# A change to a kernel

A Trainium2 kernel in raw Bass. Each change is traced through the code before it is run; then its result is given, and at the end why.

## The inputs

From the reference program:

~~~python
D_MODEL = 1024
BATCH = 1
SEQ = 1024
DEPTH = 1
DEC_BATCH = 8
DEC_SEQ = 4
PAST_LEN = 8192
PAGE_SIZE = 128
GROUP_DIM = 64
W_A = 6 * GROUP_DIM
W_B = 4 * GROUP_DIM
W_C = 6 * GROUP_DIM
D_MIX = W_A + W_B + W_C
D_IN = 2 * W_A + W_B + 3 * W_C
CONV_A_WIDTH = 31
CONV_A_HIST = CONV_A_WIDTH - 1
POOL_WINDOWS = (2, 4, 8, 16)
POOL_GROUP = W_B // len(POOL_WINDOWS)
POOL_HIST = max(POOL_WINDOWS) - 1
CONV_C_WIDTH = 3
CONV_C_HIST = CONV_C_WIDTH - 1
N_EXPERT_GROUPS = 4
EXPERTS_PER_GROUP = 4
N_EXPERTS = N_EXPERT_GROUPS * EXPERTS_PER_GROUP
TOP_K = 2
D_EXPERT = 512
LN_EPS = 1e-5
DEEPNORM_ALPHA = (2 * DEPTH) ** 0.25
DEEPNORM_BETA = (8 * DEPTH) ** -0.25
kernel_name = 'hybrid_conv_pool_shortconv_hiermoe_step'
_drawn_inputs = setup_inputs
def setup_inputs(seed: int = 0) -> dict:
    key = jax.random.key(seed)
    ks = jax.random.split(key, 32)
    f = jnp.float32
    nrm = lambda k, shape, s: jax.random.normal(k, shape, f) * s
    L = DEPTH
    return {
        'x_prompt': nrm(ks[0], (BATCH, SEQ, D_MODEL), 1.0),
        'x_sample': nrm(ks[1], (DEC_BATCH, DEC_SEQ, D_MODEL), 1.0),
        'state_conv_a': nrm(ks[2], (L, DEC_BATCH, CONV_A_HIST, W_A), 0.5),
        'state_pool_b': nrm(ks[3], (L, DEC_BATCH, POOL_HIST, W_B), 1.0),
        'state_conv_c': nrm(ks[4], (L, DEC_BATCH, CONV_C_HIST, W_C), 0.5),
        'w_in': nrm(ks[5], (L, D_MODEL, D_IN), D_MODEL ** -0.5),
        'b_in': nrm(ks[6], (L, D_IN), 0.02),
        'conv_a_w': nrm(ks[7], (L, CONV_A_WIDTH, W_A), CONV_A_WIDTH ** -0.5),
        'conv_a_b': nrm(ks[8], (L, W_A), 0.02),
        'ln_a_g': 1.0 + nrm(ks[9], (L, W_A), 0.02),
        'ln_a_b': nrm(ks[10], (L, W_A), 0.02),
        'w_pool': nrm(ks[11], (L, len(POOL_WINDOWS), POOL_GROUP, POOL_GROUP), POOL_GROUP ** -0.5),
        'pool_scale': 1.0 + nrm(ks[12], (L, W_B), 0.1),
        'conv_c_w': nrm(ks[13], (L, CONV_C_WIDTH, W_C), CONV_C_WIDTH ** -0.5),
        'w_out': nrm(ks[14], (L, D_MIX, D_MODEL), DEEPNORM_BETA * D_MIX ** -0.5),
        'b_out': nrm(ks[15], (L, D_MODEL), 0.02),
        'ln1_g': 1.0 + nrm(ks[16], (L, D_MODEL), 0.02),
        'ln1_b': nrm(ks[17], (L, D_MODEL), 0.02),
        'w_router_group': nrm(ks[18], (L, D_MODEL, N_EXPERT_GROUPS), D_MODEL ** -0.5),
        'b_router_group': nrm(ks[19], (L, N_EXPERT_GROUPS), 0.01),
        'w_router_expert': nrm(ks[20], (L, D_MODEL, N_EXPERTS), D_MODEL ** -0.5),
        'b_router_expert': nrm(ks[21], (L, N_EXPERTS), 0.01),
        'w_gate': nrm(ks[22], (L, N_EXPERTS, D_MODEL, D_EXPERT), D_MODEL ** -0.5),
        'w_up': nrm(ks[23], (L, N_EXPERTS, D_MODEL, D_EXPERT), D_MODEL ** -0.5),
        'w_down': nrm(ks[24], (L, N_EXPERTS, D_EXPERT, D_MODEL), DEEPNORM_BETA * D_EXPERT ** -0.5),
        'ln2_g': 1.0 + nrm(ks[25], (L, D_MODEL), 0.02),
        'ln2_b': nrm(ks[26], (L, D_MODEL), 0.02),
    }
def setup_inputs(seed=0):
    import zlib
    import numpy as np
    out = dict(_drawn_inputs(seed))
    spreads = {}
    factors = {'conv_a_b': 4.577,
     'ln_a_g': 20.035,
     'ln_a_b': 41.254,
     'b_out': 11.719,
     'b_router_group': 22.072,
     'b_router_expert': 20.41,
     'ln2_g': 21.992,
     'ln2_b': 21.958,
     'pool_scale': 3.786,
     'state_conv_c': 2.714}
    for name, (base, spread) in spreads.items():
        noise = np.random.default_rng([zlib.crc32(name.encode()), seed]).standard_normal(out[name].shape)
        drawn = base * np.exp(spread * noise) if base else spread * noise
        out[name] = __import__('jax').numpy.asarray(drawn.astype(out[name].dtype))
    for name, factor in factors.items():
        out[name] = (out[name] * factor).astype(out[name].dtype)
    return out
~~~

## The kernel

This version passes the check below. Parts that the changes do not touch are left out, as marked.

~~~python
from contextlib import ExitStack
import concourse.bass as bass
from concourse import mybir
F32 = mybir.dt.float32
F32R = mybir.dt.float32r
BF16 = mybir.dt.bfloat16
I32 = mybir.dt.int32
U32 = mybir.dt.uint32
ALU = mybir.AluOpType
ACT = mybir.ActivationFunctionType
AX = mybir.AxisListType.X
ds = bass.ds
P = 128
D = 1024
SEQ, DECB, DECT = 1024, 8, 4
NS = DECB * DECT
TOK = SEQ + NS
KD = D // P
NT = (TOK + P - 1) // P
# ... lines 20 to 22 left out
CA, CB, CC = WA // P, WB // P, WC // P
# ... lines 24 to 29 left out
NE = NG * EPG
F = 512
# ... lines 32 to 35 left out
MAXT = (2 * TOK + NE * (P - 1)) // P
NTAB = MAXT + 4
# ... lines 38 to 47 left out
OFF_BC = 4 * 2 * D
# ... lines 49 to 56 left out
def build(nc, x_prompt, x_sample, st_a, st_b, st_c, w_in, b_in, conv_a_w, conv_a_b, ln_a_g, ln_a_b,
# ... lines 58 to 65 left out
    with ExitStack() as ctx:
        def sb(name, shape, dt):
            return ctx.enter_context(nc.sbuf_tensor(name, shape, dt))
        sems = {}
        def S(name):
            if name not in sems:
                sems[name] = ctx.enter_context(nc.semaphore(name))
            return sems[name]
        BIG = sb("BIG", [P, 2 * KD * TOK], F32R)
        WD = sb("WD", [P, 2 * KF * D], F32R)
        TH = sb("TH", [P, 3 * D], F32R)
        RAW = sb("RAW", [P, RAWW], F32)
        MIX = sb("MIX", [P, KD * TOK], F32)
# ... lines 79 to 85 stand in the diff
            a = col[0]
            col[0] += n
            assert col[0] <= 912
            return C[:, a:a + n]
        ident, ones = const(P), const(P)
        wpool = const(CB * P)
# ... lines 92 to 95 left out
        epsc, zc = const(1), const(1)
        def pcol(block):
            return pcB[:, block:block + 1] if isinstance(block, int) else pcB[:, ds(block, 1)]
        COL_CB, COL_G, COL_B, COL_PS, COL_CW = NCH, NCH + 3, NCH + 6, NCH + 9, NCH + 11
# ... lines 100 to 125 left out
        def mx(n):
            a = moff[0]
            moff[0] += n
            assert moff[0] <= KD * TOK
            return MIX[:, a:a + n]
        def bank(b, n=512, rows=P):
            return PS[0:rows, b, 0:n]
        def rows_of(i):
            return P if i < NT - 1 else TOK - (NT - 1) * P
# ... lines 135 to 137 left out
        mv = [wpool[:, 192 + 18 * q:194 + 18 * q] for q in range(3)]
        sd = [wpool[:, 194 + 18 * q:195 + 18 * q] for q in range(3)]
        rstd = [wpool[:, 195 + 18 * q:196 + 18 * q] for q in range(3)]
        nmr = [wpool[:, 196 + 18 * q:197 + 18 * q] for q in range(3)]
        def pairs_of(n):
            return mx(n).bitcast(BF16).rearrange("p (i w) -> p i w", w=2)
        ig, igf = (mx(P // 2).bitcast(BF16) for _ in range(2))
# ... lines 145 to 157 left out
        ntf, inc, exc, ci, ci2 = (mx(NE) for _ in range(5))
# ... lines 159 to 170 left out
        table = mx(NTAB).bitcast(U32)
        idxc = mx(1).bitcast(U32)
        gate_rows, gate_part = (mx(NT * NE).rearrange("p (i e) -> p i e", i=NT) for _ in range(2))
        gates = mx(NE * NTAB)
# ... lines 175 to 177 left out
        own_at = [mx(1) for _ in range(2)]
        own_mark = mx(1)
        epso, warm = mx(1), mx(1)
        carrier = mx(8)
        xg, yrow, hid = F2[:, 0:D], F2[:, TOK:TOK + D], F2[:, 2 * TOK:2 * TOK + F]
        x1c = [RAW[:, i * D:(i + 1) * D] for i in range(8)] + [RAW[:, OFF_BC:OFF_BC + D]]
        own_rows = [MIX[:, i * D:(i + 1) * D] for i in range(2)]
        bc_g2, bc_b2 = RAW[:, OFF_BC + D:OFF_BC + 2 * D], RAW[:, OFF_BC + 2 * D:OFF_BC + 3 * D]
# ... lines 186 to 211 left out
        def conv_steps(eng, c):
# ... lines 213 to 222 left out
            for j in range(TAPS):
                w = pcA[:, j * CA + c:j * CA + c + 1]
                ins_ = (aP[:, c, j:j + 512], aP[:, c, j + 512:j + SEQ])
                for h in range(2):
# ... lines 227 to 235 left out
                    if j == 1 and h == 1:
                        tail = mix[:, c, SEQ:]
                        eng.wait_ge(S("sample_taps"), DECT * (c + 1))
                        eng.tensor_reduce(tail.rearrange("p (b t) -> p t b", b=DECB), sample_prod, AX, ALU.add
                                          ).then_inc(S("sample_conv"), 1)
                    if j == 2 and h == 1:
                        eng.wait_ge(S("sample_conv"), 2 * c + 1)
                        eng.tensor_scalar(tail, tail, pcol(COL_CB + c), None, ALU.add).then_inc(S("sample_conv"), 1)
# ... lines 244 to 259 stand in the diff
            return (i * P + rows_of(i) - 1) // GRP
        N_U, N_C, N_BG = 2 * CA, 2 * CA + CB, 2 * CA + CB + 2 * CC
        def wait_lo(eng, e, u):
            eng.wait_ge(S("unit_lo"), 6 * e + u + 1)
        def lo_unit(eng, e, u):
            _h, l = unit_parts(u)
            eng.wait_ge(S("unit_hi"), 6 * e + u + 1)
            eng.tensor_tensor(by_row(u, l), raw_rows(u), by_row(u, unit_parts(u)[0].bitcast(F32)), ALU.subtract
# ... lines 268 to 276 left out
                return unit[u].rearrange("p (s k f) -> p k s f", s=2, k=2)
            return unit_raw(u)
        def by_row(u, part):
# ... lines 280 to 286 stand in the diff
                first, last = bounds or first_last(eng, e)
                with eng.If(first < last):
                    with eng.Fori(first, last) as t:
                        tile(t, e, False)
                tile(last, e, splits)
            if tile_bounds is not None:
# ... lines 293 to 310 stand in the diff
                    src = w[0, ds(e, 1)].rearrange("a (p k) f -> p (a k) f", p=P)[:, 2 * u:2 * u + 2, :]
                    sp.dma_start(unit[u][:, h * D:(h + 1) * D].rearrange("p (k f) -> p k f", k=2), src
                                 ).then_inc(S(f"unit_raw{u}"), 16)
            else:
                v = u - 4
                src = w_down[0, ds(e, 1), v * 2 * P:(v + 1) * 2 * P, :].rearrange("a (p k) n -> p (a k) n", k=2)
                sp.dma_start(unit_raw(u), src).then_inc(S(f"unit_raw{u}"), 16)
# ... lines 318 to 328 left out
        def _(sp):
# ... lines 330 to 332 left out
            def load_w(n, q, block_):
                src = w_in[0, :, ds(block_ * P, P)].rearrange("(k p) m -> p k m", p=P)
# ... lines 335 to 341 left out
            at = 0
# ... lines 343 to 434 left out
                        sp.dma_start(gate_dram[0:SEQ, :].rearrange("(i p) e -> p i e", p=P), gate_rows[:, 0:NT - 1, :]
                                     ).then_inc(S("gates_stored"), 16)
                        sp.dma_start(gate_dram[SEQ:TOK, :], gate_rows[0:NS, NT - 1, :]).then_inc(S("gates_stored"), 16)
# ... lines 438 to 447 stand in the diff
                    M = rows_of(i)
# ... lines 449 to 461 stand in the diff
        @block.gpsimd
        def _(pool):
# ... lines 464 to 466 left out
            own(pool.memset(ident, 0.0))
# ... lines 468 to 578 left out
            def index(t):
                pool.tensor_copy(idxc, table[:, ds(t, 1)]).then_inc(S("index_copied"), 1)
            own2(pool.memset(gate_stage, 0.0))
            def gather(t):
                pool.wait_ge(S("index_copied"), t)
                pool.wait_ge(S("gates_in"), t)
                pool.tensor_tensor(carrier[:, 0:1], epsc, epsc, ALU.add)
                gather_rows()
                gather_gates()
# ... lines 588 to 595 left out
            def keep_gates(t):
                pool.tensor_copy(gates[:, ds(t * NE, NE)], gate_stage).then_inc(S("gates_in"), 1)
# ... lines 598 to 604 left out
            pool.wait_ge(S("gate_rows_in"), 16)
            keep_gates(0)
            pool.wait_ge(S("index_copied"), 1)
            pool.wait_ge(S("xe_turned"), 1)
            pool.wait_ge(S("gates_in"), 1)
            gather_rows()
            gather_gates()
            pool.wait_ge(S("rows_in"), 32)
# ... lines 613 to 621 stand in the diff
            def own_sums(h):
                pool.indirect_dma_start(own_rows[h], None, acc_dram,
                                        bass.IndirectOffsetOnAxis(ap=own_at[h].bitcast(U32), axis=0),
                                        bounds_check=TOK - 1, oob_is_err=False).then_inc(S("own_rows_in"), 16)
            def store_own(h):
                pool.indirect_dma_start(yp, bass.IndirectOffsetOnAxis(ap=own_at[h].bitcast(U32), axis=0), own_rows[h], None,
                                        bounds_check=EARLY * P - 1, oob_is_err=False).then_inc(S("own_stored"), 16)
            def scatter(t):
                pool.tensor_copy(scat, table[:, ds(t, 1)]).then_inc(S("scatter_index"), 1)
                pool.wait_ge(S("scatter_index"), t + 1)
                pool.wait_ge(S("y_copied"), t + 2)
                pool.tensor_tensor(carrier[:, 3:4], epsc, epsc, ALU.add)
# ... lines 634 to 646 stand in the diff
                pool.wait_ge(S("y_stored"), 16 * t + 16)
                pool.tensor_tensor(carrier[:, 2:3], epsc, epsc, ALU.add).then_inc(S("sums_ready"), 1)
                pool.wait_ge(S("sums_ready"), 1)
                pool.wait_ge(S("own_index"), 2)
# ... lines 651 to 701 stand in the diff
                pool.wait_ge(S("y_stored"), 16 * t + 16)
                scatter(t)
                pool.wait_ge(S("rows_in"), 16 * t + 48)
# ... lines 705 to 711 stand in the diff
                act.wait_ge(S(f"win_raw{q}"), 16 * ((n - q) // 2 + 1) if isinstance(n, int) else (n - q) * 8 + 16)
                act.activation(win[:, q, 0], wraw[q].rearrange("p (k m) -> p k m", k=KD), ACT.Copy
# ... lines 714 to 724 left out
            def evacuate(n, q, col_, func, dst_p, dst_s):
# ... lines 726 to 730 left out
                act.activation(dst_s, bank(3 * q + 2, GRP)[:, LASTP:].rearrange("p (b t) -> p b t", b=DECB),
                               func, bias=b).then_inc(S("projected"), 1)
# ... lines 733 to 802 left out
            def pool_outs(g):
                for c in range(CB):
                    misc_ready(act, f"p{c}{g}")
                    act.activation(mix[:, CA + c, g * GRP:(g + 1) * GRP], bank(MB[f"p{c}{g}"], GRP), ACT.Copy,
                                   scale=pcol(COL_PS + c)).then_inc(S("pool_out"), 1)
# ... lines 808 to 903 left out
            def xe_hi(t):
                act.wait_ge(S("xe_turned"), t + 1)
                act.activation(xe[:, 0], PS[:, 2:4, :].rearrange("p b (k m) -> p (b k) m", k=4), ACT.Copy
                               ).then_inc(S("xe_hi"), 1)
            for h, sem in enumerate(("half_turned", "xe_turned")):
                act.wait_ge(S(sem), 1)
                act.activation(xe[:, 0, 4 * h:4 * h + 4], bank(2 + h).rearrange("p (k m) -> p k m", k=4), ACT.Copy
                               ).then_inc(S("half_hi" if h == 0 else "xe_hi"), 1)
            def y_copy(t, e):
                act.wait_ge(S("unit_used"), 6 * t + 6)
                act.wait_ge(S("y_stored"), 16 * t + 16)
                act.wait_ge(S("gates_in"), t + 1)
# ... lines 916 to 931 stand in the diff
                    for u in (0, 1):
                        act.wait_ge(S("unit_used"), 6 * t + u + 1)
                        hi_unit(e + 1, u)
                he_hi(t, 0)
                silu(t, 1)
                xe_hi(t + 1)
                he_hi(t, 1)
# ... lines 939 to 947 left out
            def silu(t, h):
                if h == 0:
                    act.wait_ge(S("first_half"), t + 1)
                else:
                    act.wait_ge(S("unit_used"), 6 * t + 4)
                act.activation(hid[:, h * 256:(h + 1) * 256], bank(h)[:, 0:256], ACT.Silu).then_inc(S("silu_done"), 1)
            def he_hi(t, h):
                act.wait_ge(S("hid_turned"), 2 * t + h + 1)
                act.activation(he[:, 0, 2 * h:2 * h + 2, :],
                               bank(4)[:, h * 256:(h + 1) * 256].rearrange("p (k m) -> p k m", k=2), ACT.Copy
# ... lines 958 to 1010 stand in the diff
            for c in range(CB):
                for h in range(2):
# ... lines 1013 to 1082 left out
            def stats(i, r, sem):
                q, M = i % 2, r.shape[0]
                for h in range(2):
                    dve.bn_stats(bn[q][0:M, h], r[:, h * 512:(h + 1) * 512]).then_inc(S("bn_steps" + sem), 1)
                dve.wait_ge(S("bn_steps" + sem), 2 * (i + 1))
                dve.bn_aggr(mv[q][0:M], bn[q][0:M].rearrange("p h s -> p (h s)")).then_inc(S("stats" + sem), 1)
# ... lines 1089 to 1091 left out
                dve.reciprocal(rstd[q][0:M], sd[q][0:M]).then_inc(S("norm" + sem), 1)
                dve.wait_ge(S("norm" + sem), 2 * i + 1)
                dve.scalar_tensor_tensor(nmr[q][0:M], mv[q][0:M, 0:1], -1.0, rstd[q][0:M], ALU.mult, ALU.mult
                                         ).then_inc(S("norm" + sem), 1)
# ... lines 1096 to 1225 left out
            def xe_lo(t):
                dve.wait_ge(S("xe_hi"), t + 1)
                dve.tensor_tensor(xe[:, 1], PS[:, 2:4, :].rearrange("p b (k m) -> p (b k) m", k=4),
                                  xe[:, 0].bitcast(F32), ALU.subtract).then_inc(S("xe_lo"), 1)
            for h, sem in enumerate(("half_hi", "xe_hi")):
                dve.wait_ge(S(sem), 1)
                ins = dve.tensor_tensor(xe[:, 1, 4 * h:4 * h + 4], bank(2 + h).rearrange("p (k m) -> p k m", k=4),
                                        xe[:, 0, 4 * h:4 * h + 4].bitcast(F32), ALU.subtract)
            ins.then_inc(S("xe_lo"), 1)
            dve.wait_ge(S("table_sum"), 1)
# ... lines 1236 to 1241 stand in the diff
            dve.tensor_copy(idxc, table[:, 1:2]).then_inc(S("index_copied"), 1)
            for u in range(1, 6):
# ... lines 1244 to 1276 stand in the diff
                dve.tensor_copy(own_mark, epsc)
                dve.bn_aggr(mv[2], bn[2].rearrange("p h s -> p (h s)")).then_inc(S("own_stats"), 1)
            def own_scales(j):
                dve.wait_ge(S("own_dev"), j + 1)
                dve.reciprocal(rstd[2], sd[2]).then_inc(S("own_scales"), 1)
                dve.wait_ge(S("own_scales"), 2 * j + 1)
                dve.tensor_scalar(nmr[2], mv[2][:, 0:1], rstd[2], -1.0, ALU.mult, ALU.mult
                                  ).then_inc(S("own_scales"), 1)
            def hidden(t, h):
                dve.wait_ge(S("silu_done"), 2 * t + h + 1)
                v = hid[:, h * 256:(h + 1) * 256]
                dve.tensor_tensor(v, v, bank(h)[:, 256:512], ALU.mult).then_inc(S("hidden"), 1)
            def he_lo(t, h):
                dve.wait_ge(S("he_hi"), 2 * t + h + 1)
                dve.tensor_tensor(he[:, 1, 2 * h:2 * h + 2, :],
                                  bank(4)[:, h * 256:(h + 1) * 256].rearrange("p (k m) -> p k m", k=2),
                                  he[:, 0, 2 * h:2 * h + 2, :].bitcast(F32), ALU.subtract).then_inc(S("he_lo"), 1)
            def tile(t, e, last):
                hidden(t, 0)
                if last:
                    lo_unit(dve, e + 1, 0)
                he_lo(t, 0)
                hidden(t, 1)
                if last:
                    lo_unit(dve, e + 1, 1)
                he_lo(t, 1)
                xe_lo(t + 1)
# ... lines 1304 to 1373 stand in the diff
                return pe.transpose(out, in_, ident[0:n, 0:n])
            spin = C[:, 0:2 * P].bitcast(BF16)
            def keep_warm(n, b):
                for _ in range(n):
                    pe.matmul(bank(b), spin[:, 2 * P:3 * P], spin, start=True, stop=True, skip_group_check=True)
# ... lines 1379 to 1572 left out
            for i in range(NT - 1):
                n = NT - 1 - i
                pe.matmul(rk.rearrange("p (i e) -> p i e", i=NT)[:, i + 1:, :], TRI[:, 1, :],
                          Mb[:, i:i + 1, :].to_broadcast((P, n, NE)), start=False, stop=(i == NT - 2),
                          skip_group_check=True)
# ... lines 1578 to 1589 left out
            def turn_xe(t):
                pe.wait_ge(S("rows_in"), 16 * t + 16)
                for c in range(KD):
                    mm = turn(bank(2 + c // 4)[:, (c % 4) * P:(c % 4 + 1) * P], xg[:, c:D:KD], P)
                mm.then_inc(S("xe_turned"), 1)
# ... lines 1595 to 1605 left out
            bounds = first_last(pe, 0)
# ... lines 1607 to 1613 left out
            def tile(t, e, last, added=None):
# ... lines 1615 to 1637 left out
                for c in range(KF):
# ... lines 1639 to 1642 left out
                    if c % 2 == 1:
                        mm.then_inc(S("unit_used"), 1)
                    if c == 0:
                        pe.wait_ge(S("hidden"), 2 * t + 2)
                        turn_hid(1)
                    if c == 1:
                        pe.wait_ge(S("he_lo"), 2 * t + 2)
# ... lines 1650 to 1669 stand in the diff
        "ln2_g", "ln2_b"]
_OUTS = [(1, SEQ, D), (DECB, DECT, D), (1, 1, HA, WA), (1, DECB, HA, WA), (1, 1, HB, WB), (1, DECB, HB, WB),
         (1, 1, HC, WC), (1, DECB, HC, WC)]
# ... lines 1673 to 1688 left out
~~~

## The check

Each version is built for the chip and then run in the instruction-level simulator with its race detector on. The run must end, and the outputs must be finite and agree with the reference within bounds. A version can fail by a data race, a semaphore race, a deadlock, NaN or inf, wrong values, a read of memory that it has not written, or a refusal by the build. The simulator fills memory that was never written with NaN and refuses most reads of bytes that still belong to an earlier tile. The race detector takes semaphore waits and drains, with what follows from them, as order. Queue order serves between TensorE's matmuls and transposes, except in the row-tile case below; on another engine it does not order a compute instruction's write after an earlier compute instruction's read, whatever the distance. It also counts as data races, when nothing orders them, two engines on one PSUM bank and 32-partition quadrant, reads included; two matmuls from different row tiles of one tiling mode into one bank and quadrant; and two Pool instructions in which different Q7 cores both read or both write the same 16 partitions, the cores being counted from each operand's start partition. A wait on an engine's compute instruction covers its earlier compute instructions. Most reads of SBUF or PSUM bytes last written under another tensor's name are refused, padding included.

## Change 1, to the kernel above

~~~diff
--- before.py
+++ after.py
@@ -79,7 +79,7 @@
         F2 = sb("F2", [P, 4 * TOK], F32)
         C = sb("C", [P, 912], F32)
         TRI = sb("TRI", [P, 2, P], BF16)
-        NTI = sb("NTI", [P, 2 * NE], I32)
+        NTI = sb("NTI", [P, 2 * NE + 1], I32)
         PS = ctx.enter_context(nc.psum_tensor("PS", [P, 8, 512], F32))
         col = [0]
         def const(n):
@@ -244,16 +244,41 @@
         def out_bank(i, h):
             return ((3, 7), (0, 1))[i % 2][h]
         EARLY = 6
-        NORMS = list(range(EARLY)) + [NT] + list(range(EARLY, NT))
+        LATE = list(range(EARLY, NT))
+        NORMS = list(range(EARLY)) + [NT] + LATE
+        OWN0 = EARLY
+        POOL_SCALES = (0, 2)
+        SCALED = [k for k in range(NT + 1) if k not in POOL_SCALES]
         def norm_rows(k):
             return P if NORMS[k] == NT else rows_of(NORMS[k])
         def norm_row(k):
             return (own_rows[0] if NORMS[k] == NT else x1c[NORMS[k]])[0:norm_rows(k)]
+        def halves(a):
+            return a.rearrange("p (b n) -> p b n", b=2)
+        LATE_BANKS = [slice(4, 8, 3), slice(0, 2), slice(5, 7)]
+        def late_sum(j):
+            return PS[0:rows_of(LATE[j]), LATE_BANKS[j], :]
         def normed(k):
-            return PS[0:norm_rows(k), 2:4, :].rearrange("p b n -> p (b n)")
+            if k > OWN0:
+                return late_sum(k - OWN0 - 1)
+            if k in POOL_SCALES:
+                return halves(norm_row(k))
+            b = 0 if k in (4, 6) else 2
+            return PS[0:norm_rows(k), b:b + 2, :]
+        def norm_source(k):
+            return late_sum(k - OWN0 - 1) if k > OWN0 else halves(norm_row(k))
+        def scaled_before(k):
+            return SCALED.index(k) + 1
         own_gate = mx(1)
         y_sum = PS[:, 5:7, :].rearrange("p b n -> p (b n)")
         own_normed = PS[:, 2:4, :].rearrange("p b n -> p (b n)")
+        late_col = mx(1)
+        late_hot = [MIX[:, 2 * D + j * P:2 * D + (j + 1) * P] for j in range(len(LATE))]
+        tbn = [wpool[:, 18 * q:18 * q + 12].rearrange("p (h s) -> p h s", h=2) for q in range(4)]
+        tmv = [wpool[:, 18 * q + 12:18 * q + 14] for q in range(4)]
+        tsd = [wpool[:, 18 * q + 14:18 * q + 15] for q in range(4)]
+        trstd = [wpool[:, 18 * q + 15:18 * q + 16] for q in range(4)]
+        tnmr = [wpool[:, 18 * q + 16:18 * q + 17] for q in range(4)]
         def x_bank(i):
             return 2 + 2 * (i % 3)
         def group_of(i):
@@ -280,7 +305,7 @@
             return part.rearrange("p k (s f) -> p k s f", s=2) if u < 4 else part
         def first_last(eng, e):
             return [eng.value_load(NTI[0:1, ds(e + h * NE, 1)], min_val=0, max_val=MAXT - 1) for h in range(2)]
-        def expert_tiles(eng, tile_bounds, tile, last_first, last_second, last_alone, last_further, last_norms):
+        def expert_tiles(eng, tile_bounds, tile, last_first, last_second, last_alone):
             if tile_bounds is None:
                 eng.wait_ge(S("counts_ready"), 2)
             def one(e, splits, bounds=None):
@@ -293,18 +318,18 @@
                 one(0, True, tile_bounds)
             with eng.Fori(0 if tile_bounds is None else 1, NE - 1) as e:
                 one(e, True)
+            eng.wait_ge(S("table_ready"), 2)
             first, last = first_last(eng, NE - 1)
-            last_first(first)
-            with eng.If(last < first + 1):
-                last_alone(first)
+            tail = eng.value_load(NTI[0:1, 2 * NE:2 * NE + 1], min_val=0, max_val=MAXT - 1)
+            with eng.If(first < tail):
+                with eng.Fori(first, tail) as t:
+                    tile(t, NE - 1, False)
+            last_first(tail)
+            with eng.If(last < tail + 1):
+                last_alone(tail)
             with eng.Else():
-                last_second(nc.s_assert_within(first + 1, 1, MAXT - 1, skip_runtime_bounds_check_because=
-                                               "first + 1 is at most the expert's last tile"))
-                with eng.If(first + 1 < last):
-                    with eng.Fori(1, last - first) as j:
-                        last_further(nc.s_assert_within(first + 1 + j, 1, MAXT - 1, skip_runtime_bounds_check_because=
-                                                        "first + 1 + j is at most the expert's last tile"), j)
-            last_norms(last)
+                last_second(nc.s_assert_within(tail + 1, 1, MAXT - 1, skip_runtime_bounds_check_because=
+                                               "tail + 1 is the expert's last tile"))
         def load_unit(sp, e, u):
             if u < 4:
                 for h, w in enumerate((w_gate, w_up)):
@@ -438,10 +463,10 @@
             load_expert(1)
             with sp.Fori(2, NE) as e:
                 load_expert(e)
-            for u in range(6):
-                wait_lo(sp, NE - 1, u)
             sp.dma_start(bc_g2, ln2_g[0:1, :].to_broadcast((P, D))).then_inc(S("ln2_rows"), 16)
             sp.dma_start(bc_b2, ln2_b[0:1, :].to_broadcast((P, D))).then_inc(S("ln2_rows"), 16)
+            for u in range(3):
+                wait_lo(sp, NE - 1, u)
             sp.wait_ge(S("sums_ready"), 1)
             def load_sums(tiles):
                 for i in tiles:
@@ -449,13 +474,14 @@
                     sp.dma_start(x1c[i][0:M], acc_dram[i * P:i * P + M, :]).then_inc(S(f"tile_loaded{i}"), 16)
             load_sums(range(EARLY))
             for k, i in enumerate(NORMS):
-                if k == EARLY:
-                    sp.wait_ge(S("last_summed"), 1)
-                    load_sums(range(EARLY, NT))
                 if i < NT:
                     sp.wait_ge(S("out_ready"), k + 1)
                     sp.dma_start(ys if i == NT - 1 else yp[i * P:(i + 1) * P, :], x1c[i][0:rows_of(i)]
                                  ).then_inc(S("early_stored" if i < EARLY else "stored"), 16)
+                if k == 0:
+                    wait_lo(sp, NE - 1, 3)
+                    sp.wait_ge(S("sums_ready"), 2)
+                    load_sums(LATE)
             sp.wait_ge(S("early_stored"), 16 * EARLY)
             sp.wait_ge(S("stored"), 16 * (NT - EARLY))
             sp.wait_ge(S("own_stored"), 32)
@@ -613,9 +639,16 @@
             pool.wait_ge(S("gate_rows_in"), 32)
             keep_gates(1)
             index(2)
+            def scale_rows(k):
+                r = norm_row(k)
+                pool.wait_ge(S("out_normed"), k + 1)
+                pool.tensor_tensor(r, r, bc_g2, ALU.mult).then_inc(S("pool_scaled"), 1)
             def add_shift(k):
                 M, r = norm_rows(k), norm_row(k)
-                pool.wait_ge(S("out_scaled"), k + 1)
+                if k in POOL_SCALES:
+                    pool.wait_ge(S("pool_scaled"), POOL_SCALES.index(k) + 1)
+                else:
+                    pool.wait_ge(S("out_scaled"), scaled_before(k))
                 pool.tensor_tensor(r, r, bc_b2[0:M], ALU.add).then_inc(S("out_ready"), 1)
             def own_index(t, h):
                 pool.tensor_copy(own_at[h].bitcast(U32), table[:, ds(t, 1)]).then_inc(S("own_index"), 1)
@@ -634,13 +667,6 @@
                 pool.indirect_dma_start(acc_dram, bass.IndirectOffsetOnAxis(ap=scat, axis=0), yrow, None,
                                         bounds_check=TOK - 1, oob_is_err=False, compute_op=ALU.add
                                         ).then_inc(S("y_stored"), 16)
-            def next_rows(t):
-                pool.wait_ge(S("xe_turned"), t + 2)
-                gather(t + 2)
-                pool.wait_ge(S("rows_in"), 16 * t + 48)
-                pool.wait_ge(S("gate_rows_in"), 16 * t + 48)
-                keep_gates(t + 2)
-                index(t + 3)
             def last_first(t):
                 own_index(t, 0)
                 own_index(t + 1, 1)
@@ -651,51 +677,33 @@
                 wait_lo(pool, NE - 1, 4)
                 own_sums(0)
                 own_sums(1)
-                next_rows(t)
                 pool.wait_ge(S("ln2_rows"), 32)
                 pool.wait_ge(S("own_rows_in"), 32)
                 for i in range(EARLY):
                     pool.wait_ge(S(f"tile_loaded{i}"), 32)
-                scatter(t)
+            def early_rows(first, end):
+                for k in range(first, end):
+                    if k in POOL_SCALES:
+                        scale_rows(k)
+                    add_shift(k)
+            def own_rows_out():
+                pool.wait_ge(S("early_stored"), 16 * EARLY)
+                pool.wait_ge(S("out_ready"), OWN0 + 1)
+                store_own(0)
             def last_second(t):
-                for k in range(EARLY - 2):
-                    add_shift(k)
+                scatter(t - 1)
+                early_rows(0, 2)
                 pool.wait_ge(S("y_stored"), 16 * t + 16)
-                pool.tensor_tensor(carrier[:, 7:8], epsc, epsc, ALU.add)
-                scatter(t)
-                for k in range(EARLY - 2, EARLY + 1):
-                    add_shift(k)
-                pool.wait_ge(S("early_stored"), 16 * EARLY)
-                pool.wait_ge(S("out_ready"), EARLY + 1)
-                store_own(0)
-                pool.wait_ge(S("own_scaled"), 1)
-                pool.tensor_tensor(own_rows[1], own_rows[1], bc_b2, ALU.add).then_inc(S("own_ready"), 1)
+                pool.tensor_tensor(carrier[:, 7:8], epsc, epsc, ALU.add).then_inc(S("sums_ready"), 1)
+                early_rows(2, OWN0 + 1)
+                own_rows_out()
                 pool.wait_ge(S("own_ready"), 1)
                 store_own(1)
             def last_alone(t):
-                for k in range(EARLY + 1):
-                    add_shift(k)
-                pool.wait_ge(S("early_stored"), 16 * EARLY)
-                pool.wait_ge(S("out_ready"), EARLY + 1)
-                store_own(0)
+                pool.tensor_tensor(carrier[:, 7:8], epsc, epsc, ALU.add).then_inc(S("sums_ready"), 1)
+                early_rows(0, OWN0 + 1)
+                own_rows_out()
                 store_own(1)
-            def last_further(t, j):
-                pool.wait_ge(S("own_stored"), 16 * j + 16)
-                pool.tensor_tensor(carrier[:, 4:5], epsc, epsc, ALU.add)
-                pool.tensor_copy(own_at[1].bitcast(U32), table[:, ds(t, 1)]).then_inc(S("own_index"), 1)
-                pool.wait_ge(S("own_index"), j + 2)
-                pool.wait_ge(S("y_stored"), 16 * t + 16)
-                pool.tensor_tensor(carrier[:, 2:3], epsc, epsc, ALU.add)
-                own_sums(1)
-                next_rows(t - 1)
-                pool.wait_ge(S("own_rows_in"), 16 * j + 32)
-                pool.tensor_tensor(carrier[:, 5:6], epsc, epsc, ALU.add)
-                scatter(t)
-                pool.wait_ge(S("own_ready"), j + 1)
-                pool.tensor_tensor(carrier[:, 6:7], epsc, epsc, ALU.add)
-                store_own(1)
-            def last_norms(last):
-                add_shift(EARLY + 1)
             def tile(t, e, last):
                 pool.wait_ge(S("xe_turned"), t + 2)
                 gather(t + 2)
@@ -705,7 +713,7 @@
                 pool.wait_ge(S("gate_rows_in"), 16 * t + 48)
                 keep_gates(t + 2)
                 index(t + 3)
-            expert_tiles(pool, None, tile, last_first, last_second, last_alone, last_further, last_norms)
+            expert_tiles(pool, None, tile, last_first, last_second, last_alone)
         @block.scalar
         def _(act):
             def win_hi(n, q):
@@ -916,16 +924,24 @@
                 act.activation(yrow, PS[:, 5:7, :].rearrange("p b n -> p (b n)"), ACT.Copy,
                                scale=gates[:, ds(t * NE + e, 1)]).then_inc(S("y_copied"), 1)
             def dev(k):
-                q, M = k % 2, norm_rows(k)
+                q, M = k % 4, norm_rows(k)
                 act.wait_ge(S("stats2"), k + 1)
-                act.activation(sd[q][0:M], mv[q][0:M, 1:2], ACT.Sqrt, bias=epso[0:M]).then_inc(S("stdev2"), 1)
+                act.activation(tsd[q][0:M], tmv[q][0:M, 1:2], ACT.Sqrt, bias=epso[0:M]).then_inc(S("stdev2"), 1)
             def norm(k):
-                q, M = k % 2, norm_rows(k)
+                q, M = k % 4, norm_rows(k)
                 act.wait_ge(S("norm2"), 2 * (k + 1))
-                if k >= 1:
-                    act.wait_ge(S("out_scaled"), k)
-                act.activation(normed(k), norm_row(k), ACT.Identity, bias=nmr[q][0:M], scale=rstd[q][0:M]
+                if k in (3, 5, 6):
+                    act.wait_ge(S("out_scaled"), scaled_before({3: 1, 5: 3, 6: 4}[k]))
+                act.activation(normed(k), norm_source(k), ACT.Identity, bias=tnmr[q][0:M], scale=trstd[q][0:M]
                                ).then_inc(S("out_normed"), 1)
+            def y_halves(t, e):
+                gate = gates[:, ds(t * NE + e, 1)]
+                act.wait_ge(S("unit_used"), 6 * t + 6)
+                act.wait_ge(S("y_stored"), 16 * t + 16)
+                act.wait_ge(S("gates_in"), t + 1)
+                act.activation(yrow[:, 512:], bank(6), ACT.Copy, scale=gate).then_inc(S("y_copied"), 1)
+                act.wait_ge(S("own_added"), 2)
+                act.activation(yrow[:, 0:512], bank(5), ACT.Copy, scale=gate).then_inc(S("y_copied"), 1)
             def tile(t, e, last):
                 silu(t, 0)
                 if last:
@@ -958,53 +974,43 @@
                                ).then_inc(S("he_hi"), 1)
             def last_first(t):
                 tile(t, NE - 1, None)
-                act.activation(warm, epso, ACT.Sqrt).then_inc(S("tail_warm"), 1)
+                act.activation(warm, epso, ACT.Sqrt)
                 dev(0)
                 norm(0)
                 dev(1)
                 y_copy(t, NE - 1)
                 norm(1)
                 dev(2)
+                norm(2)
             def last_second(t):
                 silu(t, 0)
-                norm(2)
                 he_hi(t, 0)
                 silu(t, 1)
+                dev(3)
+                dev(4)
                 he_hi(t, 1)
-                for k in range(3, EARLY + 1):
-                    dev(k)
-                    norm(k)
-                    if k == 4:
-                        y_copy(t, NE - 1)
+                norm(3)
+                norm(4)
+                dev(5)
+                norm(5)
+                dev(6)
+                y_halves(t, NE - 1)
+                norm(6)
                 act.wait_ge(S("own_stats"), 1)
                 act.activation(sd[2], mv[2][:, 1:2], ACT.Sqrt, bias=epso).then_inc(S("own_dev"), 1)
                 act.wait_ge(S("own_scales"), 2)
-                act.wait_ge(S("out_scaled"), EARLY + 1)
+                act.wait_ge(S("out_scaled"), scaled_before(5))
                 act.activation(own_normed, own_rows[1], ACT.Identity, bias=nmr[2], scale=rstd[2]
                                ).then_inc(S("own_normed"), 1)
-            def last_alone(t):
-                norm(2)
-                for k in range(3, EARLY + 1):
+                for k in range(OWN0 + 1, NT + 1):
                     dev(k)
                     norm(k)
-            def last_further(t, j):
-                xe_hi(t)
-                silu(t, 0)
-                he_hi(t, 0)
-                silu(t, 1)
-                he_hi(t, 1)
-                y_copy(t, NE - 1)
-                act.wait_ge(S("own_stats"), j + 1)
-                act.activation(sd[2], mv[2][:, 1:2], ACT.Sqrt, bias=epso).then_inc(S("own_dev"), 1)
-                act.wait_ge(S("own_scales"), 2 * j + 2)
-                act.activation(own_rows[1], own_rows[1], ACT.Identity, bias=nmr[2], scale=rstd[2]
-                               ).then_inc(S("own_normed"), 1)
-            def last_norms(last):
-                for k in range(EARLY + 1, NT + 1):
+            def last_alone(t):
+                for k in range(3, NT + 1):
                     dev(k)
                     norm(k)
             act.wait_ge(S("tail_eps"), 1)
-            expert_tiles(act, None, tile, last_first, last_second, last_alone, last_further, last_norms)
+            expert_tiles(act, None, tile, last_first, last_second, last_alone)
         @block.vector
         def _(dve):
             own = Tally(S("dve_setup"))
@@ -1236,6 +1242,8 @@
             do(dve.tensor_copy(tabf, bank(6, 2 * NTAB)))
             dve.scalar_tensor_tensor(table, tabf[:, 0:NTAB], padc, tabf[:, NTAB:], ALU.add, ALU.add
                                      ).then_inc(S("table_ready"), 1)
+            dve.scalar_tensor_tensor(NTI[:, 2 * NE:], inc[:, NE - 1:NE], -2.0, exc[:, NE - 1:NE], ALU.add, ALU.max
+                                     ).then_inc(S("table_ready"), 1)
             dve.wait_ge(S("table_ready"), 1)
             dve.wait_ge(S("rows_in"), 16)
             dve.wait_ge(S("gate_rows_in"), 16)
@@ -1244,33 +1252,58 @@
                 lo_unit(dve, 0, u)
             def finish(k):
                 dve.wait_ge(S("out_normed"), k + 1)
-                dve.tensor_tensor(norm_row(k), normed(k), bc_g2[0:norm_rows(k)], ALU.mult
+                dve.tensor_tensor(halves(norm_row(k)), normed(k), halves(bc_g2[0:norm_rows(k)]), ALU.mult
                                   ).then_inc(S("out_scaled"), 1)
             def norm_stats(k):
-                if NORMS[k] == NT:
+                q, M = k % 4, norm_rows(k)
+                if k > OWN0:
+                    dve.wait_ge(S("late_summed"), k - OWN0)
+                elif k == OWN0:
                     dve.wait_ge(S("own_added"), 1)
                 else:
                     dve.wait_ge(S(f"tile_loaded{NORMS[k]}"), 32)
-                stats(k, norm_row(k), "2")
+                src = norm_source(k)
+                for h in range(2):
+                    dve.bn_stats(tbn[q][0:M, h], src[:, h, :]).then_inc(S("bn_steps2"), 1)
+                dve.wait_ge(S("bn_steps2"), 2 * (k + 1))
+                dve.bn_aggr(tmv[q][0:M], tbn[q][0:M].rearrange("p h s -> p (h s)")).then_inc(S("stats2"), 1)
             def norm_scales(k):
-                q, M = k % 2, norm_rows(k)
+                q, M = k % 4, norm_rows(k)
                 dve.wait_ge(S("stdev2"), k + 1)
-                dve.reciprocal(rstd[q][0:M], sd[q][0:M]).then_inc(S("norm2"), 1)
+                dve.reciprocal(trstd[q][0:M], tsd[q][0:M]).then_inc(S("norm2"), 1)
                 dve.wait_ge(S("norm2"), 2 * k + 1)
-                dve.tensor_scalar(nmr[q][0:M], mv[q][0:M, 0:1], rstd[q][0:M], -1.0, ALU.mult, ALU.mult
+                dve.tensor_scalar(tnmr[q][0:M], tmv[q][0:M, 0:1], trstd[q][0:M], -1.0, ALU.mult, ALU.mult
                                   ).then_inc(S("norm2"), 1)
-            def own_add(t, h):
-                r = own_rows[min(h, 1)]
-                dve.wait_ge(S("y_copied"), t + 2)
+            def late_one_hots(t):
+                dve.tensor_copy(late_col, table[:, ds(t, 1)]).then_inc(S("late_hot"), 1)
+                dve.wait_ge(S("late_hot"), 1)
+                for j, i in enumerate(LATE):
+                    dve.tensor_scalar(late_hot[j], ig, float(i * P), late_col, ALU.add, ALU.is_equal
+                                      ).then_inc(S("late_hot"), 1)
+            def own_gates(t, h):
                 dve.wait_ge(S("gates_in"), t + 1)
                 dve.tensor_copy(own_gate, gates[:, ds(t * NE + NE - 1, 1)]).then_inc(S("own_gate"), 1)
                 dve.wait_ge(S("own_gate"), h + 1)
-                dve.wait_ge(S("own_rows_in"), 16 * max(h, 1) + 16)
+                dve.wait_ge(S("own_rows_in"), 32)
+            def own_add(t):
+                own_gates(t, 0)
+                dve.wait_ge(S("y_copied"), t + 2)
                 dve.tensor_copy(own_mark, epsc)
-                dve.scalar_tensor_tensor(r, y_sum, own_gate, r, ALU.mult, ALU.add).then_inc(S("own_added"), 1)
+                dve.scalar_tensor_tensor(own_rows[0], y_sum, own_gate, own_rows[0], ALU.mult, ALU.add
+                                         ).then_inc(S("own_added"), 1)
+            def own_add_halves(t):
+                r = own_rows[1]
+                dve.wait_ge(S("unit_used"), 6 * t + 6)
+                dve.tensor_copy(own_mark, epsc)
+                dve.scalar_tensor_tensor(r[:, 0:512], bank(5), own_gate, r[:, 0:512], ALU.mult, ALU.add
+                                         ).then_inc(S("own_added"), 1)
+                dve.wait_ge(S("y_copied"), t + 2)
+                dve.tensor_copy(own_mark, epsc)
+                dve.scalar_tensor_tensor(r[:, 512:], bank(6), own_gate, r[:, 512:], ALU.mult, ALU.add
+                                         ).then_inc(S("own_added"), 1)
             def own_stats(j):
                 r = own_rows[1]
-                dve.wait_ge(S("own_added"), j + 2)
+                dve.wait_ge(S("own_added"), j + 3)
                 for h in range(2):
                     dve.bn_stats(bn[2][:, h], r[:, h * 512:(h + 1) * 512]).then_inc(S("own_steps"), 1)
                 dve.wait_ge(S("own_steps"), 2 * j + 2)
@@ -1304,70 +1337,76 @@
                 if last:
                     for u in (2, 3, 4, 5):
                         lo_unit(dve, e + 1, u)
+            def shift(k):
+                M, r = norm_rows(k), norm_row(k)
+                dve.wait_ge(S("out_scaled"), scaled_before(k))
+                dve.wait_ge(S("out_ready"), k)
+                dve.tensor_tensor(r, r, bc_b2[0:M], ALU.add).then_inc(S("out_ready"), 1)
             def last_first(t):
-                tile(t, NE - 1, False)
-                dve.wait_ge(S("ln2_rows"), 32)
-                norm_stats(0)
-                norm_scales(0)
-                norm_stats(1)
-                finish(0)
-                norm_scales(1)
-                norm_stats(2)
-                finish(1)
-                norm_scales(2)
-            def norms_on(first, last):
-                for k in range(first, last):
-                    norm_stats(k)
-                    finish(k - 1)
-                    norm_scales(k)
-            def last_second(t):
-                hidden(t, 0)
-                finish(2)
-                own_add(t - 1, 0)
-                he_lo(t, 0)
-                hidden(t, 1)
-                norm_stats(3)
-                he_lo(t, 1)
-                norm_scales(3)
-                norms_on(4, EARLY + 1)
-                own_add(t, 1)
-                own_stats(0)
-                finish(EARLY)
-                own_scales(0)
-                dve.wait_ge(S("own_normed"), 1)
-                dve.tensor_tensor(own_rows[1], own_normed, bc_g2, ALU.mult).then_inc(S("own_scaled"), 1)
-                dve.wait_ge(S("own_scaled"), 1)
-            def last_alone(t):
-                own_add(t, 0)
-                norms_on(3, EARLY + 1)
-                finish(EARLY)
-            def last_further(t, j):
-                xe_lo(t)
                 hidden(t, 0)
                 he_lo(t, 0)
                 hidden(t, 1)
+                dve.wait_ge(S("ln2_rows"), 32)
+                norm_stats(0)
                 he_lo(t, 1)
-                own_add(t, j + 1)
-                own_stats(j)
-                own_scales(j)
-                r = own_rows[1]
-                dve.wait_ge(S("own_normed"), j + 1)
-                dve.tensor_tensor(r, r, bc_g2, ALU.mult).then_inc(S("own_scaled"), 1)
-                dve.wait_ge(S("own_scaled"), j + 1)
-                dve.tensor_tensor(r, r, bc_b2, ALU.add).then_inc(S("own_ready"), 1)
-            def shift(k):
-                M, r = norm_rows(k), norm_row(k)
-                dve.wait_ge(S("out_scaled"), k + 1)
-                dve.wait_ge(S("out_ready"), k)
-                dve.tensor_tensor(r, r, bc_b2[0:M], ALU.add).then_inc(S("out_ready"), 1)
-            def last_norms(last):
-                norm_stats(EARLY + 1)
-                norm_scales(EARLY + 1)
-                norms_on(EARLY + 2, NT + 1)
-                finish(NT)
-                for k in range(EARLY + 2, NT + 1):
+                xe_lo(t + 1)
+                norm_scales(0)
+                norm_stats(1)
+                norm_stats(2)
+                norm_scales(1)
+                norm_stats(3)
+                norm_scales(2)
+                finish(1)
+            def last_second(t):
+                hidden(t, 0)
+                late_one_hots(t)
+                own_add(t - 1)
+                norm_stats(4)
+                he_lo(t, 0)
+                hidden(t, 1)
+                own_gates(t, 1)
+                he_lo(t, 1)
+                norm_scales(3)
+                norm_scales(4)
+                norm_stats(5)
+                finish(3)
+                norm_stats(6)
+                finish(4)
+                norm_scales(5)
+                own_add_halves(t)
+                norm_scales(6)
+                finish(5)
+                own_stats(0)
+                finish(6)
+                own_scales(0)
+                norm_stats(7)
+                dve.wait_ge(S("own_normed"), 1)
+                dve.tensor_tensor(own_rows[1], own_normed, bc_g2, ALU.mult).then_inc(S("own_scaled"), 1)
+                norm_scales(7)
+                dve.wait_ge(S("own_scaled"), 1)
+                dve.tensor_tensor(own_rows[1], own_rows[1], bc_b2, ALU.add).then_inc(S("own_ready"), 1)
+                norm_stats(8)
+                finish(7)
+                norm_scales(8)
+                norm_stats(9)
+                shift(7)
+                finish(8)
+                norm_scales(9)
+                shift(8)
+                finish(9)
+                shift(9)
+            def last_alone(t):
+                late_one_hots(t)
+                own_add(t)
+                norm_scales(3)
+                finish(3)
+                for k in range(4, NT + 1):
+                    norm_stats(k)
+                    norm_scales(k)
+                    finish(k)
+                for k in range(OWN0 + 1, NT + 1):
                     shift(k)
-            expert_tiles(dve, None, tile, last_first, last_second, last_alone, last_further, last_norms)
+            expert_tiles(dve, None, tile, last_first, last_second, last_alone)
         @block.tensor
         def _(pe):
             def turn(out, in_, n):
@@ -1650,20 +1689,30 @@
                         wait_lo(pe, e, 5)
             def last_first(t):
                 tile(t, NE - 1, False)
+            def late_sums(t, y_parts):
+                for j, i in enumerate(LATE):
+                    M, (b0, b1) = rows_of(i), ((4, 7), (0, 1), (5, 6))[j]
+                    pe.wait_ge(S(f"tile_loaded{i}"), 32)
+                    if j == 1:
+                        pe.wait_ge(S("out_scaled"), scaled_before(6))
+                    if j == 2:
+                        pe.wait_ge(S("own_added"), 2 * y_parts - 1)
+                    for h, b in enumerate((b0, b1)):
+                        pe.matmul(bank(b, rows=M), ident[0:M, 0:M], x1c[i][0:M, h * 512:(h + 1) * 512],
+                                  start=True, stop=False)
+                    if j == 0:
+                        pe.wait_ge(S("late_hot"), len(LATE) + 1)
+                        pe.wait_ge(S("y_copied"), t + y_parts + 1)
+                    for h, b in enumerate((b0, b1)):
+                        mm = pe.matmul(bank(b, rows=M), late_hot[j][:, 0:M], yrow[:, h * 512:(h + 1) * 512],
+                                       start=False, stop=True)
+                    mm.then_inc(S("late_summed"), 1)
             def last_second(t):
                 tile(t, NE - 1, None, 1)
+                late_sums(t, 2)
             def last_alone(t):
-                pass
-            def last_further(t, j):
-                pe.wait_ge(S("out_scaled"), EARLY + 1)
-                pe.wait_ge(S("own_scaled"), 1)
-                turn_xe(t)
-                tile(t, NE - 1, None, j + 1)
-            def last_norms(last):
-                pe.wait_ge(S("y_stored"), 16 * last + 32)
-                pe.matmul(bank(7, 128), TRI[:, 0, :], TRI[:, 0, :], start=True, stop=True, skip_group_check=True
-                          ).then_inc(S("last_summed"), 1)
-            expert_tiles(pe, bounds, tile, last_first, last_second, last_alone, last_further, last_norms)
+                late_sums(t, 1)
+            expert_tiles(pe, bounds, tile, last_first, last_second, last_alone)
 _INS = ["x_prompt", "x_sample", "state_conv_a", "state_pool_b", "state_conv_c", "w_in", "b_in", "conv_a_w",
         "conv_a_b", "ln_a_g", "ln_a_b", "w_pool", "pool_scale", "conv_c_w", "w_out", "b_out", "ln1_g", "ln1_b",
         "w_router_group", "b_router_group", "w_router_expert", "b_router_expert", "w_gate", "w_up", "w_down",
~~~

### Trace

1. Hunks in order.
- `NTI` gains one column.
- New geometry: `LATE`=[6,7,8], `NORMS`=[0..5,9,6,7,8], `SCALED`=[1,3,4,5,6,7,8,9], `LATE_BANKS` (4,7),(0,1),(5,6), `late_hot` in MIX[2048:2432], `tbn`/`tmv`/`tsd`/`trstd`/`tnmr` in wpool[0:71].
- `expert_tiles`: `tail` is loaded after `table_ready` 2; the looped tiles now come before `last_first(tail)`.
- SP: ln2 rows load first, then lo waits for u<3, early loads, and `load_sums(LATE)` after k=0.
- Pool: `scale_rows`, scatter moved to `last_second`; `next_rows`, `last_further` and `last_norms` removed.
- ACT: four-way statistics slots, `y_halves`, in-place norms.
- DVE: tail column, one-hots, half adds, reordered norms.
- PE: `late_sums`; the `last_summed` matmul removed.

2. Tail bound. `max(inc-2, exc)` with first=exc and last=inc-1 gives max(last-1, first). With first=10, last=10: tail 10, no loop, alone. With last=11: tail 10, then second 11. With last=14: the loop runs 10..12, tail 13, second 14. An empty expert gives last=first, tail=first, alone. The column is written before `table_ready` reaches 2, and each engine waits for 2 before loading it. The lines computing inc and exc are left out.

3. Counts, with T=tail. `y_copy(T)` leaves `y_copied` at T+2 by the convention of `scatter`, which waits `t + 2`. Does `scatter(t - 1)` in `last_second` fit? It waits T+2: yes. `y_halves(T+1)` waits `y_stored` 16(T+1)+16, which is scatter T's total. Its two increments take `y_copied` to T+4; `late_sums(t,2)` waits t+3=T+4, and alone waits T+2. Gates: `keep_gates(T+1)` ran in tile T-1, so `gates_in` is T+2, and `y_halves` asks T+2. The removed `next_rows` fed tiles past T+1, which no longer exist.

4. Banks 5 and 6 in `last_second`. DVE reads 5 while ACT reads 6. ACT then waits `own_added` 2 before reading 5, and DVE waits `y_copied` (T+1)+2=T+3 before reading 6. PE's j=2 write waits `own_added` 3 and has already waited T+4. Alone: `own_added` 1 and T+2. These are separate banks at every instant, as the Trainium skill's PSUM page requires.

5. Banks 2 and 3. `norm(1)` writes them; does DVE's `xe_lo(T+1)` still read? `norm(1)` waits `norm2` 4, incremented after `xe_lo` on DVE, so covered. `norm(3)` waits finish(1) (1), `norm(5)` finish(3) (2), `own_normed` finish(5) (4). All agree with `SCALED`.

6. Banks 0 and 1. `norm(4)` follows `he_hi(t,1)`, which needs the turned hidden, which needs `hidden` 2t+2; both banks are consumed by then. `norm(6)` waits finish(4) (3). PE's j=1 waits finish(6) (5). Bank 4 in j=0: PE waited `he_lo` 2t+2 in the tile. Bank 7 has no visible reader; PE's omitted tile lines cannot be checked.

7. Statistics slots modulo 4. `norm_stats(4)` rewrites slot 0: `tnmr[0]` and `trstd[0]` were read by `norm(0)`, and `finish(1)` waited `out_normed` 2. Slot 1 closes likewise. Slot 2: `norm_stats(6)` comes after `finish(3)`, which waited 4. Slot 3: `norm_stats(7)` is later still. ACT's `dev(k+4)` writes `tsd` after `norm(k)` waited for the reciprocal.

8. Buffers on SP. Early rows x1c[0..5] are RAW[0:6D], x1c[6..7] the next 2D. The waits are u<3, then u=3, consistent with raw units of 2D each. The ln2 loads at 9D and 10D now precede these waits; where units 4 and 5 lie is left out. Pool's `wait_lo(pool, NE - 1, 4)` before `own_sums` into MIX[0:2D] points to MIX for unit 4, so OFF_BC and above look outside the units. `late_hot` starts at MIX 2D; if that is unit 5's raw area, the dependence through `unit_used` and PE's `wait_lo(pe, e, 5)` orders its write.

9. Values. Early rows load after scatter T-1; late rows load after `sums_ready` 2, hence after scatter T (second) or with T unscattered (alone). `late_hot[j][p,m]` is 1 where m+128i equals the token; the matmul adds yrow into the right row of the identity copy. Row and yrow are float32. Own rows overwrite early rows after `early_stored` 96. The arithmetic matches.

10. j=2 pairs K=32 (`ident[0:32,0:32]`) with K=128 into one bank and quadrant. Both start at row 0, so they are not different row tiles of one mode; PE queue order serves and the first has start=True.

11. Deadlock walk, `last_second`. DVE `norm_stats(4)` precedes `he_lo(t,0)`; ACT `dev(4)` precedes `he_hi(t,1)`. `norm_scales(5)` waits dev(5), after `norm(4)`, which needs `norm_scales(4)`, already issued. `own_add_halves` waits `y_copied` T+3, before which ACT needs only scatter T and `norm2` 12. `norm(6)` needs `norm_scales(6)`, after the halves; of `own_added`, ACT's halves need 2 only. `norm_stats(7)` needs PE j=0: `load_sums(LATE)` needs `out_ready` 1 and `sums_ready` 2, both Pool steps dependent only on `out_normed` 1 and finish(1). PE j=1 needs finish(6). `norm_scales(7)` needs dev(7), after `own_normed`, after `own_scales`: earlier on DVE. Shift(7) waits `out_ready` 7 from Pool. No cycle. Alone runs straight through.

12. DVE reuse. `own_gates(t,1)` overwrites `own_gate` after `own_add` read it; `norm_stats(4)` in between waits `bn_steps2` 10, covering that read. `own_add_halves` writes `own_mark` twice; between them stands only the wait on `y_copied`, which does not depend on the first copy. Is this a race? It is write after write of the same constant on one in-order engine, with no reader; the check names write after read as the pair that queue order does not serve. A strict detector could object, so it stays a possibility. Elsewhere `own_stats` waits `own_added` 3 before its own copy.

13. Pool. `scale_rows(0)` waits `out_normed` 1, `add_shift` waits `pool_scaled`; both are whole-row SBUF operands starting at partition 0, legal for GpSimd. The `tail_warm` increment is dropped; no printed line waits on it.

14. Weighing. The riskiest new access is PE's late write into banks 5 and 6, closed by `pe.wait_ge(S("own_added"), 2 * y_parts - 1)`. Residual risks are the repeated `own_mark` write (a possible data race) and unseen layout lines. Nothing printed fails, so the forecast is a pass, with a data race the likeliest alternative.

Verdict before the run: it passes the check (chance of passing: 66 in 100).

### Result

The version failed with a data race.

~~~text
RaceCondition: Single-core race (core 0)
WRITE(MIX) without proper synchronization with prior op WRITE(MIX) which is DVE instruction #721, but this WRITE is only synchronized with DVE instructions through #720.
Prior Instruction I-3039 : DVE TensorCopy wait:S[unit_used]>=R[DVE_tmp_3036] out=[dt.float32@MIX_set+7098:[[8448, 128], [1, 1]]] in=[dt.float32@C_set+874:[[912, 128], [1, 1]]] 
Current Instruction I-3044 : DVE TensorCopy wait:S[y_copied]>=R[DVE_tmp_3041] out=[dt.float32@MIX_set+7098:[[8448, 128], [1, 1]]] in=[dt.float32@C_set+874:[[912, 128], [1, 1]]] 
~~~

## Trying a fix

Step 12 found it: the message's I-3039 (#721, waiting on `unit_used`) and I-3044 (waiting on `y_copied`) are the two `own_mark` copies in `own_add_halves`. DVE is known finished only through #720. The repair needs a wait on the first half's `own_added` before the second copy.

~~~diff
--- before.py
+++ after.py
@@ -1298,4 +1298,5 @@
                 dve.scalar_tensor_tensor(r[:, 0:512], bank(5), own_gate, r[:, 0:512], ALU.mult, ALU.add
                                          ).then_inc(S("own_added"), 1)
+                dve.wait_ge(S("own_added"), 2)
                 dve.wait_ge(S("y_copied"), t + 2)
                 dve.tensor_copy(own_mark, epsc)
~~~

`own_add` raises `own_added` to 1 and the first half to 2, so the wait covers the first copy. It depends only on an earlier DVE instruction and adds no cycle. The copy in `own_stats` already follows `own_added` 3, and the first copy of the halves follows `bn_steps2` 10. What remains is a later fault in the late sums or norms that the race hid; the printed waits there appear complete, so a pass is likely. Chance of passing: 80 in 100.

The patched version passed the check.

The pass confirms that the added wait orders the two copies; the patched version was not run on a chip. It cures the race and gives up only the second half's freedom to start before the first half's sum is done. That sum carries the first printed increment after the first copy; an increment on that copy itself would have ordered less. No other printed `own_mark` write needs mending.

## Why change 1 failed

The check grants queue order to TensorE and takes waits and drains as order elsewhere; the message shows that a DVE write after a write needs one too, equal constants or not. Before the change, each `own_add` waited `own_gate` `h + 1` before its copy, which covered the earlier mark. Both copies write the same constant, and no printed line reads `own_mark`, so on the printed lines the order changes no value and only the checker objects; a chip was not run.

The trace in hindsight. Step 12 found the right pair and said the intervening wait "does not depend on the first copy". It then demoted the finding because "the check names write after read as the pair that queue order does not serve". The check grants queue order to TensorE and says nothing that exempts a DVE write after a write; the absence of an exclusion was taken as probable safety.

The printed code showed it. `y_copied` T+3 comes from the `bank(6)` copy in `y_halves`. ACT reaches it after `norm(5)`, whose wait for `norm2` 12 covers DVE through `norm_scales(5)`, just before the first mark; `own_added` 2 is awaited only before the `bank(5)` copy. So the race is certain whenever `last_second` is simulated, and step 14 should have ranked it first, not as a residual risk. Its sentence "Nothing printed fails" is false for the same reason.

Step 11 says that before `y_copied` T+3 "ACT needs only scatter T and `norm2` 12". ACT also needs `unit_used`, `gates_in`, `stats2` 7 for `dev(6)`, and `out_scaled` 2 for `norm(5)`. The DVE steps these need come before the halves, so its no-cycle result stands.

The same step calls the Pool steps before `load_sums(LATE)` "dependent only on `out_normed` 1 and finish(1)". The second `sums_ready` in `last_second` also waits `y_stored` for scatter T, which needs `y_copied` T+2, and PE's j=0 also waits `late_hot` 4 and `y_copied` T+4. The DVE steps these need come before `norm_stats(7)`, so no cycle follows from them either. The patched version ran to its end.

To carry over. When an engine other than TensorE writes the same bytes twice, check that a wait or a drain before the second write covers the first, even if both write the same constant and nothing reads it. A wait on another engine's instruction counts only if that instruction is itself ordered after the first write, directly or through further engines.
